# A change to a kernel

A Trainium2 kernel in raw Bass. Each change is traced through the code before it is run; then its result is given, and at the end why.

## The inputs

From the reference program:

~~~python
D_MODEL = 1024
BATCH = 1
SEQ = 256
DEPTH = 2
DEC_BATCH = 8
DEC_SEQ = 1
PAST_LEN = 1024
PAGE_SIZE = 128
CONV_W = D_MODEL // 4
CONV_K = 31
POOL_W = D_MODEL // 4
POOL_WINDOWS = (2, 4, 8, 16)
POOL_GROUPS = len(POOL_WINDOWS)
POOL_GW = POOL_W // POOL_GROUPS
POOL_BUF = max(POOL_WINDOWS) - 1
HEAD_DIM = 64
ATTN_W = D_MODEL - CONV_W - POOL_W
N_HEADS = ATTN_W // HEAD_DIM
N_KV_HEADS = 2
IDX_HEADS = 4
IDX_DIM = 64
INDEX_TOPK = 256
ROPE_THETA = 500000.0
ROPE_FRAC = 4
Q_BLOCK = 128
D_FF = 2816
D_MIX = CONV_W + POOL_W + ATTN_W
NORM_EPS = 1e-6
IN_SPLITS = (2 * CONV_W, POOL_W, ATTN_W, N_KV_HEADS * HEAD_DIM, N_KV_HEADS * HEAD_DIM,
             IDX_HEADS * IDX_DIM, IDX_DIM, IDX_HEADS)
D_IN = sum(IN_SPLITS)
kernel_name = 'hymba_conv_pool_dsa_decoder_step'
~~~

The reference program's inputs, by name, type and shape:

~~~text
x_prompt: float32 [1, 256, 1024]
x_sample: float32 [8, 1, 1024]
cache_k: float32 [2, 80, 128, 2, 64]
cache_v: float32 [2, 80, 128, 2, 64]
cache_kidx: float32 [2, 80, 128, 64]
state_conv: float32 [2, 8, 30, 256]
state_pool: float32 [2, 8, 15, 256]
page_table: int32 [8, 8]
ffn1_norm_pre: float32 [2, 1024]
ffn1_w_gate: float32 [2, 1024, 2816]
ffn1_w_up: float32 [2, 1024, 2816]
ffn1_w_down: float32 [2, 2816, 1024]
ffn1_norm_post: float32 [2, 1024]
mix_norm_pre: float32 [2, 1024]
w_in: float32 [2, 1024, 1860]
conv_dw: float32 [2, 31, 256]
conv_dw_bias: float32 [2, 256]
conv_ln_gain: float32 [2, 256]
conv_ln_bias: float32 [2, 256]
conv_pw: float32 [2, 256, 256]
pool_w: float32 [2, 4, 64, 64]
pool_scale: float32 [2, 256]
w_out: float32 [2, 1024, 1024]
mix_norm_post: float32 [2, 1024]
ffn2_norm_pre: float32 [2, 1024]
ffn2_w_gate: float32 [2, 1024, 2816]
ffn2_w_up: float32 [2, 1024, 2816]
ffn2_w_down: float32 [2, 2816, 1024]
ffn2_norm_post: float32 [2, 1024]
~~~

## The kernel

This version passes the check below. Parts that the changes do not touch are left out, as marked.

~~~python
from contextlib import ExitStack
import numpy as np
import concourse.bass as bass
from concourse import mybir
F32, F32R, I32 = mybir.dt.float32, mybir.dt.float32r, mybir.dt.int32
AL = mybir.AluOpType
ACT = mybir.ActivationFunctionType
AX = mybir.AxisListType
D, DFF, DEPTH = 1024, 2816, 2
NP, NB = 256, 8
NT = NP + NB
KD, KF = D // 128, DFF // 128
HD, NH, IH = 64, 8, 4
PAGE, NPG = 128, 8
# ... lines 15 to 30 left out
C_ID, C_PERM, C_DUP, C_DUPP, C_SWAP, C_ONE = (128 * i for i in range(6))
C_COS = 768
C_SIN = C_COS + NT
C_CNT = C_SIN + NT
# ... lines 35 to 39 left out
NCONST = C_OWN + 128
# ... lines 41 to 46 left out
SIGNALS = dict(
# ... lines 48 to 50 left out
    x_hi=24, x_lo=24, sq_pre=24, mm_pre=24, rms_pre=3, rstd=3,
    chunk=15, perm=8, rope=8, wi_t=1, wi_mask=1, wi_x=1, wi_w=1, swap=1, lq=1,
    idx_p=4, idx_relu=4, v_t=1, v_nat=1, count=8, digit=8, conv_s=1, idx_d=1, idx_dr=1, idx_s=1, idx_x=1, pool_c=1,
    mask_p=1, mask_s=1, la=1,
# ... lines 55 to 60 left out
    step=400, pstep=60, astep=40,
)
FIRST = dict(y_new=8, w_hi=3, w_lo=3, x_hi=8, x_lo=8, sq_pre=8, mm_pre=8, rms_pre=1, rstd=1,
             unit_done=1, gs=1, us=1, mid=1, h_lo=1)
def build(nc, xT, wts, par, cst, ptab, digits, kT, vC, kxT, scT, spT,
          yT, okT, ovT, okiT, ocP, ocS, opP, opS):
    ctx = ExitStack()
    with ctx:
        at = [nc.sbuf_base + 64 - nc.sbuf_base % 64]
        def place(name, shape, dt, where=at):
            n = 4 * int(np.prod(shape[1:]))
            t = nc.alloc_sbuf_tensor_at(name, shape, dt, offset=where[0])
            where[0] += -(-n // 32) * 32
            assert where[0] <= nc.sbuf_usable_end, (name, where[0])
            return t
# ... lines 76 to 79 left out
        x_hi = place("x_hi", [128, KD, NT], F32R)
        y_at, vx_at = [at[0]], [at[0] - 4 * KD * NT]
        x_lo = place("x_lo", [128, KD, NT], F32R)
# ... lines 83 to 88 stand in the diff
        s2 = [at[0] + 4 * KD * NT]
        h_lo = place("h_lo", [128, KF, NT], F32R)
        s2_end = at[0]
        s_sq = [at[0]]
        sq = place("sq", [128, KD, NT], F32)
        s_gs0, s_gs = at[0], [at[0]]
        gs = place("gs", [128, 3, NT], F32)
        us = place("us", [128, 3, NT], F32)
        gs_end = at[0]
        rstd_post = place("rstd_post", [128, NT], F32)
        rstd = place("rstd", [128, NT], F32)
        junk = place("junk", [128, 8], F32)
        pars = place("pars", [128, NPAR], F32)
        con = place("con", [128, NCONST], F32)
        tab = place("tab", [1, NB * NPG], I32)
        epsb = place("epsb", [128, 2], F32)
        s_kx = [at[0]]
        s_dg = [at[0]]
        kx = place("kx", [128, 4, PAST], F32)
        kx_end = at[0]
        dgw = place("dgw", [128, 2, CK, 32], F32, s_dg)
        cpart = place("cpart", [128, 4, 2 * NP], F32, s_dg)
        assert s_dg[0] <= kx_end
        kv = place("kv", [128, KV, PAST], F32)
        LA = place("LA", [128, 2 * 136], F32)
        LQ = place("LQ", [128, 4, 32], F32)
        gp = place("gp", [128, 2, 30 + NP], F32)
        pp = place("pp", [128, 2, PB + NP], F32)
# ... lines 117 to 122 stand in the diff
        ak = place("ak", [128, NT], F32, s1)
        av = place("av", [128, NT], F32, s1)
        X = place("X", [128, NS], F32, s1)
        crs = place("crs", [128, NT], F32, s1)
        assert s1[0] <= s1_end
# ... lines 128 to 132 left out
        vn = place("vn", [128, 2, 128], F32, s2)
        kiw = place("kiw", [128, NT], F32, s2)
        equal = place("equal", [128, NS], F32, [s2[0]])
# ... lines 136 to 142 stand in the diff
        kn = place("kn", [128, 4], F32)
        best = place("best", [128, 8], F32)
        best0 = place("best0", [128, 8], F32)
# ... lines 146 to 173 left out
        assert s_kx[0] <= kx_end and s_gs[0] <= gs_end and s_sq[0] <= s_gs0
        PS = ctx.enter_context(nc.psum_tensor("PS", [128, 8, 512], F32))
        sem = {n: ctx.enter_context(nc.semaphore(n)) for n in SIGNALS}
# ... lines 177 to 186 left out
        ident = con[:, C_ID:C_ID + 128]
        own_rows = ident.rearrange("p (q t h) -> p h q t", q=4, t=4)[:, :, :, 0:2]
        heads = lambda t: t.rearrange("p (h q s) -> p h q s", h=NH, q=4)
        ones = con[:, C_ONE:C_ONE + 128]
        CONV_BANKS = (3, 4, 5, 7)
        def at_layer(L, name, k):
            return L * SIGNALS[name] + (k + FIRST.get(name, 0))
        ffn_loop = (KF - 1) // 3
        @block.sync
        def _(sp):
            def unit(n, i=0):
# ... lines 198 to 200 left out
                src = wts[n] if isinstance(i, int) else \
                    wts[bass.ds(i * RAW + n, 1)].rearrange("a p n -> p (a n)")
                sp.dma_start(raw[:, n % RAW, :], src).then_inc(raw_full[n % RAW], 16)
# ... lines 204 to 220 left out
            sp.dma_start(con[:, C_ONE:C_COS], cst[:, C_ONE:C_COS]).then_inc(inputs, 16)
            for n in range(4):
                unit(n)
            sp.dma_start(con[:, 0:C_ONE], cst[:, 0:C_ONE]).then_inc(tables, 16)
            sp.dma_start(con[:, C_COS:C_WXM], cst[:, C_COS:C_WXM]).then_inc(tables, 16)
# ... lines 226 to 276 left out
        def raw_ready(e, L, u, i=0):
            e.wait_ge(raw_full[u % RAW], L * (16 * UNITS // RAW) + i * 16 + 16 * (u // RAW + 1))
        def split_free(e, L, u, i=0):
            e.wait_ge(sem["unit_done"], at_layer(L, "unit_done", i * RAW + (u - SPLIT + 1)))
        @block.scalar
        def _(act):
            def split(L, u, i=0, first=False):
                raw_ready(act, L, u, i)
                if not first:
                    split_free(act, L, u, i)
                act.activation(w_hi[:, u % SPLIT, :], raw[:, u % RAW, :], ACT.Copy).then_inc(sem["w_hi"], 1)
            def warm(i, func):
                act.activation(junk[:, i:i + 1], epsb[:, 0:1], func)
            def pre(L, k0, gain, u):
                for i, d in enumerate(ORDER):
                    act.wait_ge(sem["h_new"], at_layer(L, "h_new", k0 + i + 1))
                    act.activation(x_hi[:, d, :], h[:, d, :], ACT.Copy,
# ... lines 294 to 297 left out
                act.activation(rstd[:, :], PS[:, 7, 0:NT], ACT.Sqrt,
                               scale=1.0 / D, bias=epsb[:, 0:1]).then_inc(sem["rms_pre"], 1)
            def post(L, n, nxt):
                for d in range(KD):
# ... lines 302 to 307 left out
                    if d == 0:
                        act.activation(y[:, 0, :], PS[:, 0, 0:NT], ACT.Copy).then_inc(sem["y_out"], 1)
# ... lines 310 to 312 left out
                four, at = (1, 0) if n == 1 else (4, 1)
                act.activation(rstd_post[:, :], PS[:, 0, 0:NT], ACT.Sqrt,
                               scale=four / D, bias=epsb[:, at:at + 1]).then_inc(sem["rms_post"], 1)
                pre(L, 8 * n, nxt, (U_FFN, U_FFN2, UNITS)[n] + 2)
                warm(1 + n, ACT.Tanh if n == 0 else ACT.Silu)
            def ffn(L, u0, f0):
# ... lines 319 to 321 left out
                def hi(f, k, i=0):
                    act.wait_ge(sem["mid"], at_layer(L, "mid", i * 3 + (f0 + f + 1)))
                    out = h_hi[:, k, :] if isinstance(k, int) else h_hi[:, bass.ds(k, 1), :]
                    act.activation(out, us[:, f % 3, :], ACT.Copy).then_inc(sem["h_hi"], 1)
# ... lines 326 to 340 left out
                split(L, u0 + 66)
            def mixer(L):
                u0 = U_MIX
# ... lines 344 to 351 stand in the diff
                                                 (6, relu0[:, 0:2, :]), (7, relu0[:, 2:4, :]))):
                    act.wait_ge(sem["idx_p"], at_layer(L, "idx_p", n + 1))
                    act.activation(
                        out, PS[:, bank, 0:out.shape[1] * out.shape[2]].rearrange("p (a b) -> p a b", a=2),
# ... lines 356 to 361 left out
                split(L, u0 + 9)
                act.wait_ge(sem["idx_s"], at_layer(L, "idx_s", 1))
                act.activation(X[:, 0:PAST], PS[:, 4:6, :].rearrange("p a b -> p (a b)"), ACT.Copy)
# ... lines 365 to 375 stand in the diff
                            act.activation(cpart[:, i, :], PS[:, bank, :], ACT.Copy).then_inc(sem["c_part"], 1)
                act.wait_ge(sem["chunk"], at_layer(L, "chunk", 15))
                for c in range(2):
                    act.activation(pp[:, c, PB:], xp[:, c, 0:NP], ACT.Copy)
                    ins = act.activation(stp[:, c, :, PB], xp[:, c, NP:], ACT.Copy)
# ... lines 381 to 386 left out
                def exps(j):
                    act.wait_ge(sem["s_masked"], at_layer(L, "s_masked", j + 1))
                    for a in range(2):
                        for b, (lo, hi) in enumerate(((0, 256), (256, 384))):
# ... lines 391 to 396 left out
                for j in range(4):
                    if j < 3:
                        exps(j + 1)
                    for a in range(2):
# ... lines 401 to 403 left out
                        act.activation(pT[:, a, :], PS[:, (7, 0)[a], 0:384], ACT.Copy).then_inc(sem["p_tc"], 1)
                    act.wait_ge(sem["o_p"], at_layer(L, "o_p", j + 1))
                    act.activation(h_hi[:, 4 + j, 0:NP], PS[:, 1, 0:NP], ACT.Copy).then_inc(sem["o_hi"], 1)
# ... lines 407 to 414 left out
                act.activation(pTs[:, :, :].rearrange("p c (q r) -> p c q r", q=4),
                               PS[:, 6:8, :].rearrange("p a b -> p (a b)").rearrange(
                                   "p (c q x) -> p c q x", c=NPG, q=4)[:, :, :, 0:16], ACT.Copy).then_inc(sem["p_stc"], 1)
# ... lines 418 to 423 left out
                act.activation(cp_hi[:, :, :], cacc[:, :, :], ACT.Copy).then_inc(sem["c_hi"], 1)
                act.wait_ge(sem["pool_y"], at_layer(L, "pool_y", 1))
                act.activation(pl_hi[:, :, :], pw[:, :, :], ACT.Copy).then_inc(sem["pl_hi"], 1)
                act.wait_ge(sem["c_out"], at_layer(L, "c_out", 1))
                act.activation(h_hi[:, 0:2, :], PS[:, 4:6, 0:NT], ACT.Copy).then_inc(sem["c_ohi"], 1)
                act.wait_ge(sem["unit_done"], at_layer(L, "unit_done", u0 + N_IN))
                for c in range(2):
                    ins = act.activation(h_hi[:, 2 + c, :], PS[:, 6 + c, 0:NT], ACT.Copy,
# ... lines 432 to 439 left out
                act.activation(h_hi[:, 4:8, NP:], ms[:, :, :], ACT.Copy).then_inc(sem["o_shi"], 1)
# ... lines 441 to 445 left out
            for u in range(TAIL):
                act.wait_ge(raw_full[u], 16)
                act.activation(w_hi[:, u, :], raw[:, u, :], ACT.Copy).then_inc(sem["w_hi"], 1)
# ... lines 449 to 463 left out
        def _(dve):
            tt, ts, stt = dve.tensor_tensor, dve.tensor_scalar, dve.scalar_tensor_tensor
            def split(L, u, i=0):
                raw_ready(dve, L, u, i)
                split_free(dve, L, u, i)
                dve.wait_ge(sem["w_hi"], L * UNITS + i * RAW + (u + 1))
                tt(w_lo[:, u % SPLIT, :], raw[:, u % RAW, :],
                    w_hi[:, u % SPLIT, :].bitcast(F32), AL.subtract).then_inc(sem["w_lo"], 1)
            def pre_lo(L, k, i, gain):
                d = ORDER[i]
                dve.wait_ge(sem["x_hi"], at_layer(L, "x_hi", k + i + 1))
                stt(x_lo[:, d, :], h[:, d, :], pars[:, gain + d:gain + d + 1],
                    x_hi[:, d, :].bitcast(F32), AL.mult, AL.subtract).then_inc(sem["x_lo"], 1)
            steps = [0]
            def step(L, ins):
                steps[0] += 1
                ins.then_inc(sem["step"], 1)
                return steps[0]
            def after(L, k):
                dve.wait_ge(sem["step"], at_layer(L, "step", k))
            def post(L, n, gain, nxt):
                for d in range(0, KD, 2):
                    dve.wait_ge(sem["sq_post"], at_layer(L, "sq_post", 8 * n + d + 2))
                    tt(sq[:, d, :], sq[:, d, :], sq[:, d + 1, :], AL.add).then_inc(sem["y_sum"], 1)
                split(L, (U_FFN, U_FFN2, UNITS)[n] + 1)
                dve.wait_ge(sem["rms_post"], at_layer(L, "rms_post", n + 1))
                after(L, step(L, dve.reciprocal(rstd_post[:, :], rstd_post[:, :])))
                for i in range(KD + 2):
                    if i < KD:
                        d = ORDER[i]
                        stt(y[:, d, :], PS[:, d, 0:NT] if d else y[:, d, :], pars[:, gain + d:gain + d + 1],
                            rstd_post[:, :], AL.mult, AL.mult).then_inc(sem["y_new"], 1)
# ... lines 496 to 499 left out
                dve.reciprocal(rstd[:, :], rstd[:, :]).then_inc(sem["rstd"], 1)
            def ffn(L, n, u0, f0):
                def gate(f, i=0):
# ... lines 503 to 505 left out
                    tt(gs[:, f % 3, :], PS[:, 2 * (f % 3), 0:NT], rstd[:, :], AL.mult).then_inc(sem["gs"], 1)
                def up(f, i=0):
                    dve.wait_ge(sem["unit_done"], at_layer(L, "unit_done", i * RAW + (u0 + 2 * f + 2)))
                    dve.wait_ge(sem["h_lo"], at_layer(L, "h_lo", i * 3 + (f0 + max(f - 2, 0))))
                    tt(us[:, f % 3, :], PS[:, 2 * (f % 3) + 1, 0:NT], rstd[:, :], AL.mult).then_inc(sem["us"], 1)
                def lo(f, k, i=0):
# ... lines 512 to 516 left out
                    tt(out, us[:, f % 3, :], hi.bitcast(F32), AL.subtract).then_inc(sem["h_lo"], 1)
                dve.wait_ge(sem["rstd"], at_layer(L, "rstd", n))
# ... lines 519 to 531 left out
                with dve.Fori(0, 3) as i:
                    for k in range(48, 54):
                        split(L, u0 + k, i)
# ... lines 535 to 541 stand in the diff
                        ins = stt(out, src, by[0], by[1], AL.mult, AL.mult)
# ... lines 543 to 559 stand in the diff
                    if c == 0:
                        dve.wait_ge(state_full, L * 32 + 32)
                    stt(gp[:, c, CK - 1:], cg[:, c, 0:NP], 1.0, cv[:, c, 0:NP], AL.add, AL.mult)
                    stt(stc[:, c, :, CK - 1], cg[:, c, NP:], 1.0, cv[:, c, NP:], AL.add, AL.mult).then_inc(sem["glu"], 1)
                def add_heads(acc, r, c0, blk):
                    dve.wait_ge(sem["idx_relu"], at_layer(L, "idx_relu", 2 * blk + 2))
                    seen = con[:, c0:c0 + acc.shape[1]]
                    for hd in range(IH):
                        k = step(L, stt(acc[:, :], r[:, (hd % 2) * 2 + hd // 2, :],
                                        wi[:, 1 - blk, hd:hd + 1], seen, AL.mult, AL.add))
                        after(L, k)
# ... lines 571 to 580 left out
                linked = lambda ins: after(L, step(L, ins))
                def count_above_zero():
                    dve.wait_ge(sem["idx_x"], at_layer(L, "idx_x", 1))
                    dve.memset(prefix, 0)
                    return step(L, ts(Z[:, :], X[:, :], 0.0, 0.0, AL.is_ge, AL.add, accum_out=cnt))
                def signs(counted):
                    after(L, counted)
                    linked(ts(reach, cnt, float(TOPK_S), None, AL.is_ge))
                    ts(rank, reach, float(2 * TOPK_S - NS - 1), float(NS - TOPK_S + 1), AL.mult, AL.add)
                    linked(ts(sign, reach, 2.0, -1.0, AL.mult, AL.add))
                    linked(ts(Z[:, :], X[:, :], sign, None, AL.mult))
                def count(i):
                    if i == 0:
                        linked(tt(trial, prefix, radi[:, 0:1], AL.bitwise_or))
                    linked(ts(ties[:, :], Z[:, :], trial.bitcast(F32), 0.0, AL.is_ge, AL.add, accum_out=cnt))
                    tt(reach, cnt, rank, AL.is_ge).then_inc(sem["count"], 1)
                def digit(i):
                    dve.wait_ge(sem["digit"], at_layer(L, "digit", i + 1))
                    unit = 2.0 ** SHIFTS[i]
                    linked(ts(found, PS[:, 6, 448 + i:449 + i], unit if SHIFTS[i] else 0.5, -unit, AL.mult, AL.add))
                    if i < len(SHIFTS) - 1:
                        tt(trial, found, radi[:, i + 1:i + 2], AL.bitwise_or)
                    linked(tt(prefix, prefix, found, AL.bitwise_or))
                    if i < len(SHIFTS) - 1:
                        linked(tt(trial, trial, prefix, AL.bitwise_or))
                dve.wait_ge(tables, 48)
                dve.wait_ge(layout, 256)
# ... lines 608 to 623 stand in the diff
                tt(w4[:, :, 0:16].rearrange("p m (a e) -> p m a e", a=2)[:, :, :, 0:IH],
                    kiw[:, NP:].rearrange("p (m a) -> p m a", a=2).unsqueeze(3).to_broadcast([128, 4, 2, IH]),
                    con[:, C_WIM:C_WIM + 32].rearrange("p (m a b) -> p m a b", m=4, a=2), AL.mult).then_inc(sem["wi_mask"], 1)
                split(L, u0 + 6)
                plain(4, cg[:, 0, :])
# ... lines 629 to 634 stand in the diff
                    dve.tensor_copy(kn[rows, :], ki[rows, NP + half:NT:2])
                    for hd in range(IH):
                        own = hd % 2 == half
                        src = qi[rows, hd // 2, NP + half:NT:2] if own else \
                            PS[rows, 3, (hd // 2) * NB + half:(hd // 2) * NB + NB:2]
                        ins = dve.tensor_copy(flat[rows, 8 * half + hd:8 * half + hd + 97:32], src)
# ... lines 641 to 645 left out
                plain(6, cg[:, 1, :])
                add_heads(wk1, relu, C_CA1, 0)
                add_heads(wk0, relu0, C_CA0, 1)
                glu(1)
# ... lines 650 to 656 stand in the diff
                              [128, 2, NB, CK]), AL.mult))
                linked(dve.tensor_reduce(cacc[:, :, NP:], ctmp[:, :, :, :], AX.X, AL.add))
                for c in range(2):
                    ins = ts(cacc[:, c, NP:], cacc[:, c, NP:], pars[:, DWB + c:DWB + c + 1], None, AL.add)
# ... lines 661 to 687 stand in the diff
                digit(4)
                count(5)
                for c in range(2):
# ... lines 691 to 707 stand in the diff
                top8()
                dve.wait_ge(sem["pool_c"], at_layer(L, "pool_c", 1))
                for g in range(4):
                    rows, w = slice(64 * (g % 2), 64 * (g % 2) + 64), 2 << g
                    ins = dve.tensor_reduce(pw[rows, g // 2, NP:], stp[rows, g // 2, :, PB + 1 - w:], AX.X, AL.add)
# ... lines 713 to 717 left out
                a = step(L, ts(bias1[:, :], wk1[:, :], TAKEN / 2, -BIG, AL.is_gt, AL.mult))
                b = step(L, ts(bias0[:, :], wk0[:, :], TAKEN / 2, -BIG, AL.is_gt, AL.mult))
                after(L, a)
                step(L, tt(bias1[:, :], bias1[:, :], con[:, C_CA1:C_CA1 + 256], AL.add))
                after(L, b)
                after(L, step(L, tt(bias0[:, :], bias0[:, :], con[:, C_CA0:C_CA0 + 128], AL.add)))
                def masked(j):
# ... lines 725 to 728 left out
                    linked(tt(s, PS[:, 2:4, 0:384], bias[:, :].unsqueeze(1).to_broadcast([128, 2, 384]), AL.add))
                    dve.tensor_reduce(spm[:, j % 2, 0:4:2], s[:, :, 0:256], AX.X, AL.max)
                    k = step(L, dve.tensor_reduce(spm[:, j % 2, 1:4:2], s[:, :, 256:384], AX.X, AL.max))
                    after(L, k)
                    ts(spm[:, j % 2, :], spm[:, j % 2, :], -SCALE, None, AL.mult).then_inc(sem["s_masked"], 1)
                def norm(j):
                    dve.wait_ge(sem["p_exp"], at_layer(L, "p_exp", j + 1))
                    after(L, step(L, dve.reciprocal(sps[:, j % 2, :], sps[:, j % 2, :])))
                    for b, (lo, hi) in enumerate(((0, 256), (256, 384))):
                        t = sp_[:, j % 2, :, lo:hi]
                        ins = tt(t, t, sps[:, j % 2, b:4:2].unsqueeze(2).to_broadcast([128, 2, hi - lo]), AL.mult)
                    ins.then_inc(sem["p_norm"], 1)
                def above():
                    digit(7)
                    linked(tt(thr, prefix.bitcast(F32), sign, AL.mult))
                    linked(ts(Z[:, :], X[:, :], thr, 0.0, AL.is_gt, AL.add, accum_out=cnt))
                    ts(room, cnt, -1.0, float(TOPK_S), AL.mult, AL.add)
                def equals():
                    linked(ts(equal[:, :], X[:, :], thr, None, AL.is_equal))
                    return step(L, dve.tensor_tensor_scan(ties[:, :], equal[:, :], equal[:, :], 0.0, AL.add, AL.bypass))
                def chosen(ranked):
                    after(L, ranked)
                    linked(stt(ties[:, :], ties[:, :], room, equal[:, :], AL.is_le, AL.mult))
                    return step(L, stt(Z[:, :], Z[:, :], -1.0, ties[:, :], AL.add, AL.add))
                def heads_out(j):
                    dve.wait_ge(sem["o_hi"], at_layer(L, "o_hi", j + 1))
                    tt(h_lo[:, 4 + j, 0:NP], PS[:, 1, 0:NP],
# ... lines 756 to 781 left out
                ts(smx[:, 1:2], smx[:, 0:1], -SCALE, None, AL.mult).then_inc(sem["s_smax"], 1)
                dve.wait_ge(sem["p_sexp"], at_layer(L, "p_sexp", 1))
                after(L, step(L, dve.reciprocal(smx[:, 3:4], smx[:, 2:3])))
                ts(psm[:, :], psm[:, :], smx[:, 3:4], None, AL.mult).then_inc(sem["p_snorm"], 1)
                dve.wait_ge(sem["p_snorm"], at_layer(L, "p_snorm", 1))
                ts(heads(dg[:, :]), own_rows, psm[:, PAST:], None, AL.mult).then_inc(sem["dg"], 1)
# ... lines 788 to 793 left out
                tt(cp_lo[:, :, :], cacc[:, :, :], cp_hi[:, :, :].bitcast(F32), AL.subtract).then_inc(sem["c_lo"], 1)
                dve.wait_ge(sem["pl_hi"], at_layer(L, "pl_hi", 1))
                tt(pl_lo[:, :, :], pw[:, :, :], pl_hi[:, :, :].bitcast(F32), AL.subtract).then_inc(sem["pl_lo"], 1)
                dve.wait_ge(sem["c_ohi"], at_layer(L, "c_ohi", 1))
                tt(h_lo[:, 0:2, :], PS[:, 4:6, 0:NT], h_hi[:, 0:2, :].bitcast(F32), AL.subtract).then_inc(sem["c_olo"], 1)
# ... lines 799 to 815 left out
                tt(h_lo[:, 4:8, NP:], ms[:, :, :], h_hi[:, 4:8, NP:].bitcast(F32), AL.subtract).then_inc(sem["o_slo"], 1)
# ... lines 817 to 819 left out
            dve.memset(LA[:, :], 0.0).then_inc(sem["unit_done"], 1)
# ... lines 821 to 827 left out
            for u in range(TAIL):
                dve.wait_ge(raw_full[u], 16)
                dve.wait_ge(sem["w_hi"], u + 1)
                tt(w_lo[:, u, :], raw[:, u, :], w_hi[:, u, :].bitcast(F32), AL.subtract).then_inc(sem["w_lo"], 1)
            for i, d in enumerate(ORDER):
                dve.wait_ge(sem["x_hi"], i + 1)
                stt(x_lo[:, d, :], h[:, d, :], pars[:, PRE1 + d:PRE1 + d + 1],
                    x_hi[:, d, :].bitcast(F32), AL.mult, AL.subtract).then_inc(sem["x_lo"], 1)
            dve.wait_ge(sem["rms_pre"], 1)
            dve.reciprocal(rstd[:, :], rstd[:, :]).then_inc(sem["rstd"], 1)
# ... lines 838 to 842 left out
            with dve.Fori(0, DEPTH) as L:
# ... lines 844 to 849 left out
                dve.sem_inc(sem["step"], SIGNALS["step"] - steps[0])
        @block.tensor
        def _(pe):
# ... lines 853 to 866 left out
            def post_sums(L, n):
# ... lines 868 to 874 left out
                for _ in range(WARM):
                    pe.matmul(PS[:, 0, NT:512], ones, con[:, C_COS:C_COS + 512 - NT], start=True, stop=True)
# ... lines 877 to 882 left out
            def first_units(L, n, u0):
                split_ready(L, u0 + 1)
                for i, d in enumerate(ORDER):
                    pre_sum(L, n, i)
                    pe.wait_ge(sem["x_hi"], at_layer(L, "x_hi", 8 * n + i + 1))
                    for part in range(2):
                        w = (u0 + part) % SPLIT
                        pe.matmul(PS[:, part, 0:NT], w_hi[:, w, col(d)], x_hi[:, d, :], start=(i == 0), stop=False)
                        pe.matmul(PS[:, part, 0:NT], w_lo[:, w, col(d)], x_hi[:, d, :], start=False, stop=False)
                    pe.wait_ge(sem["x_lo"], at_layer(L, "x_lo", 8 * n + i + 1))
                    for part in range(2):
                        ins = pe.matmul(PS[:, part, 0:NT], w_hi[:, (u0 + part) % SPLIT, col(d)], x_lo[:, d, :],
# ... lines 895 to 897 left out
            def ffn(L, n, u0, f0):
                def gate_up(f, i=0):
                    for part in range(2):
                        u = u0 + 2 * f + part
                        split_ready(L, u, i)
                        pe.wait_ge(sem[("gs", "us")[part]], at_layer(L, ("gs", "us")[part], i * 3 + (f0 + max(f - 2, 0))))
                        ins = rows_by_k(PS[:, 2 * (f % 3) + part, 0:NT], u, x_hi, x_lo)
# ... lines 905 to 929 left out
            def mixer(L):
                u0 = U_MIX
                def unit(m, each=None):
                    split_ready(L, u0 + m)
# ... lines 934 to 942 stand in the diff
                              start=True, stop=True).then_inc(sem["digit"], 1)
                def taps(first, rounds):
                    for r in range(first, first + rounds):
                        for c in range(2):
                            for j in range(4):
                                k = 4 * r + j
                                for i, bank in enumerate(CONV_BANKS):
                                    if k < CK:
                                        rows = slice(32 * i, 32 * i + 32)
                                        ins = pe.matmul(PS[32 * j:32 * j + 32, bank, NP * c:NP * c + NP],
# ... lines 953 to 960 left out
                        ins = pe.matmul(PS[32 * i:32 * i + 32, 7, :], stack[:, :], cpart[:, i, :],
                                        start=True, stop=True)
                    ins.then_inc(sem["c_fold"], 1)
# ... lines 964 to 974 stand in the diff
                unit(4)
                pe.wait_ge(sem["rope"], at_layer(L, "rope", 1))
                pe.wait_ge(sem["wi_mask"], at_layer(L, "wi_mask", 1))
                pe.matmul(PS[:, 2, 0:128], w4[:, :, :].rearrange("p a b -> p (a b)"), ones, start=True, stop=True).then_inc(sem["wi_x"], 1)
                pe.wait_ge(sem["rope"], at_layer(L, "rope", 2))
                for c in range(2):
                    ins = pe.matmul(PS[:, 3, NB * c:NB * c + NB], con[:, C_SWAP:C_SWAP + 128], qi[:, c, NP:],
# ... lines 982 to 984 left out
                pe.wait_ge(sem["rope"], at_layer(L, "rope", 3))
                pe.wait_ge(sem["wi_w"], at_layer(L, "wi_w", 1))
                for blk, (q0, n) in enumerate(((128, 256), (0, 128))):
                    for hf in range(2):
                        rows = slice(64 * hf, 64 * hf + 64)
                        for c in range(2):
                            ins = pe.matmul(PS[:, 4 + 2 * blk + hf, n * c:n * c + n], qi[rows, c, q0:q0 + 128],
                                            ki[rows, 0:n], start=True, stop=True)
# ... lines 993 to 1005 left out
                unit(7)
                pe.wait_ge(sem["idx_dr"], at_layer(L, "idx_dr", 1))
                for c in range(2):
# ... lines 1009 to 1015 stand in the diff
                pe.wait_ge(sem["idx_relu"], at_layer(L, "idx_relu", 4))
                pe.wait_ge(sem["chunk"], at_layer(L, "chunk", 9))
                pe.wait_ge(sem["idx_x"], at_layer(L, "idx_x", 1))
                for b in range(2):
                    ins = pe.transpose(PS[:, 6, 128 + 128 * b:256 + 128 * b], av[:, 128 * b:128 * b + 128], ident)
                ins.then_inc(sem["v_t"], 1)
                taps(0, 2)
                pe.wait_ge(sem["v_nat"], at_layer(L, "v_nat", 1))
# ... lines 1024 to 1045 stand in the diff
                queries = lambda s, q: LA[:, 128 * s + 32 * q:128 * s + 32 * q + 32]
                def keys(s):
                    if s == 0:
                        pe.wait_ge(sem["la"], at_layer(L, "la", 1))
# ... lines 1050 to 1058 left out
                def scores(j):
                    if j == 0:
                        pe.wait_ge(sem["rope"], at_layer(L, "rope", 8))
                    else:
                        pe.wait_ge(sem["s_masked"], at_layer(L, "s_masked", j))
                    for a in range(2):
                        rows = slice(64 * a, 64 * a + 64)
                        pe.matmul(PS[:, 2 + a, 0:256], aq[rows, j, 128:256], ak[rows, 0:256], start=True, stop=True)
                        ins = pe.matmul(PS[:, 2 + a, 256:384], aq[rows, j, 0:128], ak[rows, 0:128],
# ... lines 1068 to 1075 left out
                for j in range(4):
                    pe.wait_ge(sem["p_norm"], at_layer(L, "p_norm", j + 1))
                    for a in range(2):
# ... lines 1079 to 1082 left out
                        else:
                            pe.wait_ge(sem["chunk"], at_layer(L, "chunk", 15))
                        p = sp_[:, j % 2, a, :]
                        for n, c in enumerate((256, 0, 128)):
# ... lines 1087 to 1123 left out
                def values(s):
# ... lines 1125 to 1131 left out
                    for c in range(NPG):
                        for q in range(KV):
                            at = 16 * q + 8 * s
# ... lines 1135 to 1181 left out
            for i, d in enumerate(ORDER):
# ... lines 1183 to 1188 left out
        def _(pool):
# ... lines 1190 to 1194 left out
            def ffn(L, f0):
                def mid(f, i=0):
                    pool.wait_ge(sem["silu"], at_layer(L, "silu", i * 3 + (f0 + f + 1)))
                    pool.wait_ge(sem["us"], at_layer(L, "us", i * 3 + (f0 + f + 1)))
                    pool.tensor_tensor(us[:, f % 3, :], gs[:, f % 3, :], us[:, f % 3, :], AL.mult).then_inc(sem["mid"], 1)
# ... lines 1200 to 1203 left out
            def add(L, n):
                for i, d in enumerate(ORDER):
                    pool.wait_ge(sem["y_new"], at_layer(L, "y_new", 8 * n + i + 1))
                    pool.tensor_tensor(h[:, d, :], h[:, d, :], y[:, d, :], AL.add).then_inc(sem["h_new"], 1)
# ... lines 1208 to 1216 left out
            with pool.Fori(0, DEPTH) as L:
# ... lines 1218 to 1222 left out
                add(L, 0)
# ... lines 1224 to 1231 left out
                for c in range(2):
                    pool.tensor_tensor(dgw[:, c, :, :],
                                       stack[:, :].unsqueeze(1).to_broadcast([128, CK, 32]),
                                       pars[:, DW + CK * c:DW + CK * c + CK].unsqueeze(2).to_broadcast([128, CK, 32]),
                                       AL.mult).then_inc(sem["diag"], 1)
                pool.wait_ge(sem["rope"], at_layer(L, "rope", 4))
                pool.dma_start(out(okT), ak[:, :]).then_inc(stored, 16)
                pool.dma_start(out(ovT), av[:, :]).then_inc(stored, 16)
                pool.wait_ge(sem["unit_done"], at_layer(L, "unit_done", U_MIX + N_IN - 1))
                pool.dma_start(out(okiT), ki[0:64, :]).then_inc(stored, 16)
                with pool.Fori(0, NPG) as g:
                    for q in (2, 3):
                        at = pool.value_load(tab[0:1, bass.ds(g + 2 * q * NPG, 1)], min_val=0, max_val=kT.shape[1] - 1)
                        pool.dma_start(vx[:, q, bass.ds(g * PAGE, PAGE)],
                                       vC[bass.ds(L, 1), bass.ds(at, 1)].rearrange("a b p n -> (a b p) n")) \
# ... lines 1247 to 1250 left out
                total_of = lambda o, a, b: pool.tensor_tensor(o, a, b, AL.add)
# ... lines 1252 to 1259 left out
                pstep(L, pool.tensor_tensor(pw[:, :, :], pw[:, :, :],
                                            con[:, C_CNT:C_CNT + 2 * NT].rearrange("p (a b) -> p a b", a=2), AL.mult))
                pool.tensor_tensor(pw[:, :, :], pw[:, :, :], xp[:, :, :], AL.subtract).then_inc(sem["pool_y"], 1)
                add(L, 1)
                pool.wait_ge(stored, L * 112 + 112)
                ffn(L, KF)
                add(L, 2)
# ... lines 1267 to 1273 left out
def _constants():
    c = np.zeros((128, NCONST), np.float32)
    r = np.arange(128)
    c[r, C_ID + r] = 1
    rot = r % 64
    for first in (C_PERM, C_DUPP):
        for row in range(128):
            if rot[row] < 16:
                src, sign = (row + 8, -1) if rot[row] < 8 else (row - 8, 1)
                c[src if first == C_PERM else src % 64, first + row] = sign
    c[r % 64, C_DUP + r] = 1
# ... lines 1285 to 1289 left out
    c[:, C_COS:C_COS + NT] = 1
    for row in range(128):
        if rot[row] < 16:
            c[row, C_COS:C_COS + NT] = np.cos(ang[rot[row] % 8])
            c[row, C_SIN:C_SIN + NT] = np.sin(ang[rot[row] % 8])
# ... lines 1295 to 1310 left out
def kernel(**inputs):
# ... lines 1312 to 1323 left out
    for layer in range(DEPTH):
# ... lines 1325 to 1337 left out
        for g in range(4):
            at = 64 * (g % 2)
# ... lines 1340 to 1373 left out
    ki = g["okiT"].transpose(0, 2, 1)
# ... lines 1375 to 1382 left out
~~~

## The check

Each version is built for the chip and then run in the instruction-level simulator with its race detector on. The run must end, and the outputs must be finite and agree with the reference within bounds. A version can fail by a data race, a semaphore race, a deadlock, NaN or inf, wrong values, a read of memory that it has not written, or a refusal by the build. The simulator fills memory that was never written with NaN and refuses most reads of bytes that still belong to an earlier tile.

## Change 1, to the kernel above

~~~diff
--- before.py
+++ after.py
@@ -83,6 +83,7 @@
         y = place("y", [128, KD, NT], F32, y_at)
         vx = place("vx", [128, NB - KV, PAST], F32, vx_at)
         assert vx_at[0] <= at[0]
+        s_heads = [at[0]]
         s1 = [at[0] + 4 * KD * NT]
         h_hi = place("h_hi", [128, KF, NT], F32R)
         s1_end = at[0]
@@ -117,6 +118,9 @@
         osb = place("osb", [128, 2, 128], F32)
         stc = place("stc", [128, 2, NB, CK], F32)
         stp = place("stp", [128, 2, NB, PB + 1], F32)
+        turn = place("turn", [128, 2, NT], F32, s_heads)
+        part = place("part", [128, 2, 2, NT], F32, s_heads)
+        assert s_heads[0] <= s1[0]
         qi = place("qi", [128, 2, NT], F32, s1)
         ki = place("ki", [128, NT], F32, s1)
         aq = place("aq", [128, 4, NT], F32, s1)
@@ -136,7 +140,6 @@
         rd = place("rd", [128, NS], F32, s2)
         assert s2[0] <= s2_end
         Z = place("Z", [128, NS], F32)
-        rtmp = place("rtmp", [128, 2, NT], F32)
         wi = place("wi", [128, 2, IH], F32)
         w4 = place("w4", [128, 4, 32], F32)
         wx = place("wx", [128, 128], F32)
@@ -344,8 +347,17 @@
                 def tanh(c):
                     act.wait_ge(sem["chunk"], at_layer(L, "chunk", 5 + 2 * c))
                     act.activation(cg[:, c, :], cg[:, c, :], ACT.Tanh, scale=0.5).then_inc(sem["tanh"], 1)
-                for m in range(3, 7):
+                ropes = [0]
+                def rope(x, bank):
+                    ropes[0] += 1
+                    act.wait_ge(sem["perm"], at_layer(L, "perm", ropes[0]))
+                    act.activation(x, PS[:, bank, 0:NT], ACT.Copy).then_inc(sem["rope"], 1)
+                for m in range(3, 6):
                     split(L, u0 + m)
+                rope(qi[:, 0, :], 2)
+                rope(qi[:, 1, :], 3)
+                split(L, u0 + 6)
+                rope(ki[:, :], 4)
                 tanh(0)
                 split(L, u0 + 7)
                 for n, (bank, out) in enumerate(((4, relu[:, 0:2, :]), (5, relu[:, 2:4, :]),
@@ -365,11 +377,14 @@
                 act.activation(X[:, PAST:], PS[:, 6, 0:1], ACT.Copy).then_inc(sem["idx_x"], 1)
                 split(L, u0 + 10)
                 split(L, u0 + 11)
+                rope(ak[:, :], 2)
                 act.wait_ge(sem["v_t"], at_layer(L, "v_t", 1))
                 act.activation(vn[:, :, :], PS[:, 6, 128:384].rearrange(
                     "p (a b) -> p a b", a=2), ACT.Copy).then_inc(sem["v_nat"], 1)
                 for m in range(12, 18):
                     split(L, u0 + m)
+                    if 13 <= m < 17:
+                        rope(aq[:, m - 13, :], 2)
                     if m == 15:
                         act.wait_ge(sem["conv"], at_layer(L, "conv", 1))
                         for i, bank in enumerate(CONV_BANKS):
@@ -535,7 +550,7 @@
                 split(L, u0 + 66)
             def mixer(L):
                 u0 = U_MIX
-                perms, ropes = [0], [0]
+                turns = [0]
                 def chunk(m, *outs):
                     dve.wait_ge(sem["unit_done"], at_layer(L, "unit_done", u0 + m + 1))
                     for n, (out, src, by) in enumerate(outs):
@@ -543,17 +558,13 @@
                     ins.then_inc(sem["chunk"], 1)
                 def plain(m, out):
                     chunk(m, (out, PS[:, 6 if m == 2 else m % 2, 0:NT], (1.0, rstd[:, :])))
-                def rope(x, bank, own=None):
-                    perms[0] += 1
-                    dve.wait_ge(sem["perm"], at_layer(L, "perm", perms[0]))
-                    tmp = rtmp[:, ropes[0] % 2, :]
-                    if ropes[0] >= 2:
-                        dve.wait_ge(sem["rope"], at_layer(L, "rope", ropes[0] - 1))
-                    tt(tmp, PS[:, bank, 0:NT], con[:, C_SIN:C_SIN + NT], AL.mult)
-                    b = step(L, tt(x, x if own is None else own, con[:, C_COS:C_COS + NT], AL.mult))
-                    after(L, b)
-                    ropes[0] += 1
-                    tt(x, x, tmp, AL.add).then_inc(sem["rope"], 1)
+                def products(m, also=()):
+                    slot = turns[0] % 2
+                    if turns[0] >= 2:
+                        dve.wait_ge(sem["perm"], at_layer(L, "perm", turns[0] - 1))
+                    turns[0] += 1
+                    src = PS[:, 6 if m == 2 else m % 2, 0:NT]
+                    chunk(m, *also, *((part[:, slot, i, :], src, (1.0, turn[:, i, :])) for i in range(2)))
                 plain_cv = lambda m, c: chunk(m, (cv[:, c, :], PS[:, m % 2, 0:NT], (0.5, rstd[:, :])))
                 def glu(c):
                     dve.wait_ge(sem["tanh"], at_layer(L, "tanh", c + 1))
@@ -608,16 +619,16 @@
                 dve.tensor_reduce(stack[:, :], ident.rearrange("p (q c) -> p c q", q=4), AX.X, AL.add) \
                     .then_inc(sem["stack"], 1)
                 dve.wait_ge(sem["rstd"], at_layer(L, "rstd", 1))
-                plain(0, qi[:, 0, :])
+                for i, at_ in enumerate((C_COS, C_SIN)):
+                    k = step(L, tt(turn[:, i, :], rstd[:, :], con[:, at_:at_ + NT], AL.mult))
+                after(L, k)
+                products(0)
                 split(L, u0 + 3)
-                plain(1, qi[:, 1, :])
+                products(1)
                 split(L, u0 + 4)
-                plain(2, kiw[:, :])
-                rope(qi[:, 0, :], 2)
-                rope(qi[:, 1, :], 3)
+                products(2, [(kiw[:, :], PS[:, 6, 0:NT], (1.0, rstd[:, :]))])
                 split(L, u0 + 5)
                 plain_cv(3, 0)
-                rope(ki[:, :], 5, own=PS[:, 4, 0:NT])
                 dve.wait_ge(sem["wi_t"], at_layer(L, "wi_t", 1))
                 dve.tensor_copy(wi[:, :, :], PS[:, 6, 0:256].rearrange(
                     "p (a b) -> p a b", a=2)[:, :, 64:64 + IH]).then_inc(sem["wi_w"], 1)
@@ -629,6 +640,7 @@
                 dve.wait_ge(sem["wi_x"], at_layer(L, "wi_x", 1))
                 stt(wx[:, :], PS[:, 2, 0:128], IH ** -0.5, con[:, C_OWN:C_OWN + 128], AL.mult, AL.mult)
                 dve.wait_ge(sem["swap"], at_layer(L, "swap", 1))
+                dve.wait_ge(sem["rope"], at_layer(L, "rope", 3))
                 flat = LQ[:, :, :].rearrange("p a b -> p (a b)")
                 for half in range(2):
                     rows = slice(64 * half, 64 * half + 64)
@@ -650,7 +662,7 @@
                 for _ in range(3):
                     top8()
                 split(L, u0 + 9)
-                plain(7, ak[:, :])
+                products(7)
                 top8()
                 linked(tt(ctmp[:, :, :, :], stc[:, :, :, :],
                           pars[:, DW:DW + 2 * CK].rearrange("p (a b) -> p a b", a=2).unsqueeze(2).to_broadcast(
@@ -661,27 +673,22 @@
                 ins.then_inc(sem["conv_s"], 1)
                 split(L, u0 + 10)
                 plain(8, av[:, :])
-                counted_ = count_above_zero()
-                rope(ak[:, :], 2)
-                signs(counted_)
+                signs(count_above_zero())
                 count(0)
                 split(L, u0 + 11)
-                plain(9, aq[:, 0, :])
+                products(9)
                 digit(0)
                 count(1)
                 split(L, u0 + 12)
-                plain(10, aq[:, 1, :])
-                rope(aq[:, 0, :], 2)
+                products(10)
                 digit(1)
                 count(2)
                 split(L, u0 + 13)
-                plain(11, aq[:, 2, :])
-                rope(aq[:, 1, :], 2)
+                products(11)
                 digit(2)
                 count(3)
                 split(L, u0 + 14)
-                plain(12, aq[:, 3, :])
-                rope(aq[:, 2, :], 2)
+                products(12)
                 digit(3)
                 count(4)
                 split(L, u0 + 15)
@@ -691,17 +698,15 @@
                     dve.wait_ge(sem["unit_done"], at_layer(L, "unit_done", u0 + 13 + c + 1))
                     p = PS[:, (13 + c) % 2, 0:NT]
                     tt(xp[:, c, :], p, rstd[:, :], AL.mult).then_inc(sem["chunk"], 1)
-                    if c == 0:
-                        rope(aq[:, 3, :], 2)
-                        dve.wait_ge(sem["rope"], at_layer(L, "rope", 8))
-                        blocks = LA[:, :].rearrange("p (s x) -> p s x", s=2)[:, :, 0:128].rearrange(
-                            "p s (q h) -> p s q h", q=4)
-                        for j in range(4):
-                            src = aq[:, j, NP:].rearrange("p (q s) -> p s q", s=2)
-                            dve.tensor_copy(blocks[0:64, :, :, j], src[0:64])
-                            ins = dve.tensor_copy(blocks[64:128, :, :, 4 + j], src[64:128])
-                        ins.then_inc(sem["la"], 1)
                     split(L, u0 + 16 + c)
+                dve.wait_ge(sem["rope"], at_layer(L, "rope", 8))
+                blocks = LA[:, :].rearrange("p (s x) -> p s x", s=2)[:, :, 0:128].rearrange(
+                    "p s (q h) -> p s q h", q=4)
+                for j in range(4):
+                    src = aq[:, j, NP:].rearrange("p (q s) -> p s q", s=2)
+                    dve.tensor_copy(blocks[0:64, :, :, j], src[0:64])
+                    ins = dve.tensor_copy(blocks[64:128, :, :, 4 + j], src[64:128])
+                ins.then_inc(sem["la"], 1)
                 digit(5)
                 count(6)
                 top8()
@@ -934,9 +939,15 @@
                     if m > 2:
                         pe.wait_ge(sem["chunk"], at_layer(L, "chunk", m - 1))
                     rows_by_k(PS[:, 6 if m == 2 else m % 2, 0:NT], u0 + m, x_hi, x_lo, each).then_inc(sem["unit_done"], 1)
-                def perm(m, x, bank, which=C_PERM):
+                turns = [0]
+                def perm(m, bank, own=C_ID, other=C_PERM):
                     pe.wait_ge(sem["chunk"], at_layer(L, "chunk", m + 1))
-                    return pe.matmul(PS[:, bank, 0:NT], con[:, which:which + 128], x, start=True, stop=True)
+                    slot = turns[0] % 2
+                    turns[0] += 1
+                    for i, which in enumerate((own, other)):
+                        ins = pe.matmul(PS[:, bank, 0:NT], con[:, which:which + 128], part[:, slot, i, :],
+                                        start=(i == 0), stop=(i == 1))
+                    ins.then_inc(sem["perm"], 1)
                 def digit(i):
                     pe.wait_ge(sem["count"], at_layer(L, "count", i + 1))
                     pe.matmul(PS[:, 6, 448 + i:449 + i], con[:, C_OWN:C_OWN + 128], rad[:, 1:2],
@@ -964,11 +975,10 @@
                 first_units(L, 0, u0)
                 pe.wait_ge(tables, 48)
                 unit(2)
-                perm(0, qi[:, 0, :], 2).then_inc(sem["perm"], 1)
-                perm(1, qi[:, 1, :], 3).then_inc(sem["perm"], 1)
+                perm(0, 2)
+                perm(1, 3)
                 unit(3)
-                perm(2, kiw[:, :], 4, C_DUP)
-                perm(2, kiw[:, :], 5, C_DUPP).then_inc(sem["perm"], 1)
+                perm(2, 4, C_DUP, C_DUPP)
                 for b in range(2):
                     ins = pe.transpose(PS[:, 6, 128 * b:128 * b + 128], kiw[:, 128 * b:128 * b + 128], ident)
                 ins.then_inc(sem["wi_t"], 1)
@@ -1009,7 +1019,7 @@
                     pe.matmul(PS[:, 4 + c, :], wx[:, :], rd[:, 512 * c:512 * c + 512], start=True, stop=True)
                 pe.matmul(PS[:, 6, 0:1], wx[:, :], rd[:, PAST:], start=True, stop=True).then_inc(sem["idx_s"], 1)
                 unit(8)
-                perm(7, ak[:, :], 2).then_inc(sem["perm"], 1)
+                perm(7, 2)
                 unit(9)
                 pe.wait_ge(sem["glu"], at_layer(L, "glu", 2))
                 pe.wait_ge(sem["diag"], at_layer(L, "diag", 2))
@@ -1024,22 +1034,22 @@
                 digit(0)
                 unit(10)
                 pe.wait_ge(sem["rope"], at_layer(L, "rope", 4))
-                perm(9, aq[:, 0, :], 2).then_inc(sem["perm"], 1)
+                perm(9, 2)
                 taps(2, 2)
                 digit(1)
                 unit(11)
                 pe.wait_ge(sem["rope"], at_layer(L, "rope", 5))
-                perm(10, aq[:, 1, :], 2).then_inc(sem["perm"], 1)
+                perm(10, 2)
                 taps(4, 2)
                 digit(2)
                 unit(12)
                 pe.wait_ge(sem["rope"], at_layer(L, "rope", 6))
-                perm(11, aq[:, 2, :], 2).then_inc(sem["perm"], 1)
+                perm(11, 2)
                 taps(6, 2)
                 digit(3)
                 unit(13)
                 pe.wait_ge(sem["rope"], at_layer(L, "rope", 7))
-                perm(12, aq[:, 3, :], 2).then_inc(sem["perm"], 1)
+                perm(12, 2)
                 digit(4)
                 unit(14)
                 fold()
~~~

### Trace

1. The hunks, in order.
- Allocation: `s_heads` starts at h_hi's first byte. `turn` and `part` are placed there, and `rtmp` is removed.
- ACT: new `rope(x, bank)` waits `perm`, copies PSUM bank 2, 3 or 4 out and increments `rope`. It is called for qi0, qi1, ki, ak and aq0..3.
- DVE: `rope` is removed. `products` writes two `part` tiles through `chunk`, and `turn` holds rstd·cos and rstd·sin. A wait on `rope` 3 is added before the kn/LQ copies, and the LA block moves after `split(16)` and `split(17)`.
- PE: `perm` becomes two accumulating matmuls over `part`, in banks 2, 3, 4 and then 2 again. Bank 5 is dropped.
- Pool: unchanged, but it waits on `rope`.

2. Space and overlay. `turn` is 2·264·4 = 2112 bytes and `part` is 4·264·4 = 4224, in all 6336, against 8·264·4 = 8448 up to `s1[0]`. The assert holds. The bytes are h_hi[:, 0:2] (turn) and h_hi[:, 2:6] (part). Could `vx` or `y` reach them? `assert vx_at[0] <= at[0]` stands before `s_heads`, and `y` takes x_lo's size. Neither reaches them.

3. Does the mixer overwrite `turn` or `part` too early? `h_hi[:, 4 + j, 0:NP]` is written after `o_p`, which follows `scores`. That waits `rope` 8, which follows the last perm. h_hi[:, 0:2] is written after `c_out`, and the last read of `turn` is products(12), far earlier on DVE: c_out depends on cp_lo, which follows on that queue. At the start, the first FFN's reads of h_hi come before its output, its squares and the `rstd` wait at 3L+2. Closed.

4. Semaphore totals. perm is called for 0, 1, 2, 7, 9, 10, 11, 12, so 8, equal to `perm=8`. ACT ropes are 2 + 1 + 1 + 4 = 8, equal to `rope=8`. chunk still gets one increment per m from 0 to 12 plus two for xp, so 15. `step` is topped up by `SIGNALS["step"] - steps[0]`.

5. Slots of `part`. Products 0 and 1 fill slots 0 and 1. Product 2 refills slot 0 after perm 1. Product 7 refills slot 1 after perm 2. Products 9 to 12 wait perm 3, 4, 5, 6, and each is the perm that read the same slot two turns earlier. PE uses the same alternation. `turn`: both tt carry `step`, and `after(L, k)` waits for both before use. `tables` 48 has been waited on by then. Closed.

6. Arithmetic. Before, the result was x·cos + P(x)·sin. Now it is x·cos + P(x·sin). Sources are row ± 8 within the first 16 of 64 rows, and the angle is `ang[rot % 8]`, so the source's sine equals the destination's. C_DUPP reads `src % 64`, with the same angle, and C_DUP gets the cosine the same way. Rows 64 and up of kiw have zero weight in both tables. The values agree.

7. PSUM. `start=(i == 0)` clears the bits of the bank, and the second matmul adds. No other group is open in the bank that each perm writes: taps use 3, 4, 5, 7, and start after the perms in banks 3 and 4. Bank 2: ACT's read ends at rope 1, and wi_x waits rope 1. Bank 3: swap waits rope 2. Bank 4: idx_p waits rope 3. Perm 9 to 12 wait rope 4 to 7, and scores waits rope 8. DVE's read of wx's bank 2 precedes chunk 8, which perm(7) waits for. Closed. ACT writes SBUF from PSUM in fp32, and PE operands are in SBUF, so the operands are legal.

8. Deadlock by ACT order? ACT does splits 3 to 5, then waits perm 1, 2. PE runs unit(2), perm(0), perm(1) with no wait on rope. For ak: after split 11, perm 4 needs unit(8) and chunk 8, neither of which needs rope 4. Middle trip: rope(aq0) comes after split 13. It needs perm 5, which needs unit(10), rope 4 and chunk 10; DVE gives chunk 10 before digit(0). At m = 15: rope(aq2) needs perm 7, and PE issues that before `taps(6, 2)`, so the later `conv` wait follows. At m = 16: rope(aq3) needs perm 8, after unit(13), rope 7 and chunk 13; products(12) precedes digit(3). The moved LA block needs DVE's split 17, for which ACT's split 17 follows rope 8 and needs at most earlier units; unit(14) precedes `fold()` and `keys`. SPLIT's value is left out, but no cycle shows.

9. DVE's reads of roped data: the kn/LQ copies read ki and qi, now written by ACT, and the added `rope` 3 wait covers them. LA reads aq after rope 8. PE reads qi for swap after rope 2, and qi and ki for idx after rope 3. Each is covered.

10. The Pool readers:
`pool.wait_ge(sem["rope"], at_layer(L, "rope", 4))`
`pool.dma_start(out(okT), ak[:, :])`
`pool.dma_start(out(ovT), av[:, :])`.
ak is written by the ACT copy that raises rope to 4, so okT is covered. Who writes av? DVE's `plain(8, av[:, :])`, signalling chunk 9. Before the change DVE ran plain(8), then count_above_zero, then `rope(ak[:, :], 2)`, so rope 4 on the same queue stood behind the av write. Now rope 4 is raised by ACT.

11. Does anything before the new rope 4 imply chunk 9? Its causes are ACT's queue up to split 11, and perm 4. Perm 4 is PE after unit(8) with chunk 8, that is products(7). Unit(8) itself waits chunk 7. After products(7), DVE still runs top8, the `ctmp` product, `tensor_reduce`, the bias adds and split 10 before plain(8). Could ACT's split 11 imply it? It waits for raw data and for an earlier unit to be done. Even unit(9) requires only chunk 8. So no printed path leads from the av write to rope 4.

12. Does Pool get the order elsewhere? Its preceding printed work is `diag`, multiplying stack by pars, and neither operand depends on av. Lines 1224 to 1231 are left out; no printed line between diag and ovT waits `chunk`. The PE side does wait chunk 9 before transposing av, but it signals v_t, which Pool does not wait for in the printed lines. The suspicion stays open and is followed to failure: the DMA's read of av and DVE's write of av are unordered. DVE has substantial work left, so the DMA can even read old bytes from the h_hi region.

13. The remaining Pool read, okiT, takes ki, written at rope 3 on ACT. Rope 4 comes from the same strict-FIFO queue, so it is covered. vx loads touch x_hi and x_lo bytes only, not `part`.

14. Weighing. Slots, PSUM banks, arithmetic, counts and queue order all hold. One fault remains: moving rope from DVE to ACT took away the order that rope 4 gave between `plain(8, av)` and the `ovT` store. It exists in each layer, and a race detector should report it before any output comparison. The forecast is a data race on av in SBUF.

Verdict before the run: it fails with a data race (chance of passing: 6 in 100).

### Result

The version read memory that it had not written, or went out of bounds.

~~~text
RuntimeError: Attempt to read data for sbuf tensor av_86 (id: 43) accessed memory that's potentially conflicting with
  - h_hi_57 (line 72, 
~~~

## Trying a fix

Steps 10 to 12 found this fault. The refused `av_86` is the `ovT` store's source on Pool, and `h_hi_57` is the older tensor on those bytes; the rest of the message is cut. The repair must put `chunk` 9 before that store. A wait on Pool restores just this order.

~~~diff
--- before.py
+++ after.py
@@ -1247,4 +1247,5 @@
                 pool.wait_ge(sem["rope"], at_layer(L, "rope", 4))
                 pool.dma_start(out(okT), ak[:, :]).then_inc(stored, 16)
+                pool.wait_ge(sem["chunk"], at_layer(L, "chunk", 9))
                 pool.dma_start(out(ovT), av[:, :]).then_inc(stored, 16)
                 pool.wait_ge(sem["unit_done"], at_layer(L, "unit_done", U_MIX + N_IN - 1))
~~~

`plain(8, av[:, :])` raises `chunk` to 9, so the store now reads finished data in both layers. Later increments of `chunk` come from the same DVE queue, after the counted ones, and no total changes. Unit 8 and chunk 9 need nothing printed from Pool after `diag`, so no cycle appears. The other readers of roped data hold. What remains is a fault hidden by the early stop or in left-out lines. Chance of passing: 85 in 100.

The patched version passed the check.

The run bears out that the missing order before the `ovT` store caused the refusal, and shows no second fault in the simulator; the patched version was not run on a chip. The added wait cures the fault. It keeps all of the change and leaves the `okT` store ahead of it. It gives up only the freedom of the `ovT` store to start before chunk 9. The printed code shows no other place to mend.

## Why change 1 failed

The rule that decides the case is the checker's refusal of bytes belonging to an earlier tile, stated with the check. Before the change, the place of `plain(8, av[:, :])` ahead of `rope(ak[:, :], 2)` in DVE's program protected the store. A chip has the same missing order: the engines are independent and synchronize only through semaphores, so old bytes could go into `ovT` with no error (not run).

The trace in hindsight. Steps 10 to 12 reached the right pair. Step 14 chose the wrong kind of failure: "a race detector should report it before any output comparison". It assumed that the unordered pair would be reported as a race, and did not ask which report comes first when the read runs ahead of the write.

Step 12 already held the answer: "the DMA can even read old bytes from the h_hi region". Together with the check's text, which says that most reads of bytes that still belong to an earlier tile are refused, this made a refused read a better forecast than a data race, though the exact timing could not be proved from the page.

The recount of the slots, the 8 perms, the 8 ropes, the 15 chunks and the 6336 of 8448 bytes agrees with the trace. The trace named no second fault, and the patched version met none.

To carry over. When a signal moves to another engine, list every waiter and each buffer it reads, since the old engine's queue order may have covered a second buffer. If that buffer overlays another tile and its bytes still belong to that tile, expect most reads that run ahead of the write to be refused as the earlier tile's bytes, before they are called a race.
